# Regrouped score matmuls and PSUM bank use in the attention stream, with a PE mode-switch cost in the planner

A Trainium2 kernel in Tile, reviewed for correctness before it was run.

## The reference

~~~python
import math
import jax, jax.numpy as jnp
from jax import lax
import numpy as np
D_MODEL = 1024
BATCH = 1
SEQ = 512
DEPTH = 1
HEAD_DIM = 64
A_HEADS = 6
A_BRANCHES = ((128, 1), (512, 4), (2048, 16))
B_HEADS = 4
B_KEY_DIM = 32
B_VAL_DIM = 64
B_GATE_RANK = 16
B_GATE_TAU = 16.0
B_CHUNK = 16
C_HEADS = 6
C_BLOCK = 256
C_TOPK = 3
C_QCHUNK = 16
REL_BUCKETS = 32
REL_MAX_DIST = 2048
D_FF = 4 * D_MODEL
EPS = 1e-6
NEG_INF = -1e30
A_WIDTH = A_HEADS * HEAD_DIM
B_QK = B_HEADS * B_KEY_DIM
B_WIDTH = B_HEADS * B_VAL_DIM
C_WIDTH = C_HEADS * HEAD_DIM
MIX_WIDTH = A_WIDTH + B_WIDTH + C_WIDTH
IN_SIZES = (A_WIDTH, A_WIDTH, A_WIDTH, B_QK, B_QK, B_WIDTH, B_WIDTH, B_GATE_RANK, C_WIDTH, C_WIDTH, C_WIDTH)
IN_WIDTH = sum(IN_SIZES)
kernel_name = "hybrid_dilated_gla_moba_block"
def rmsnorm(x, w):
    xf = x.astype(jnp.float32)
    y = xf * lax.rsqrt(jnp.mean(xf * xf, axis=-1, keepdims=True) + EPS)
    return (y * w.astype(jnp.float32)).astype(x.dtype)
def rel_bucket(dist):
    n = jnp.maximum(dist, 0)
    exact = REL_BUCKETS // 2
    logv = jnp.log(jnp.maximum(n, 1).astype(jnp.float32) / exact) / math.log(REL_MAX_DIST / exact)
    large = jnp.minimum(exact + (logv * (REL_BUCKETS - exact)).astype(jnp.int32), REL_BUCKETS - 1)
    return jnp.where(n < exact, n, large)
def dilated_branch(q, k, v, bias_a, window, dilation):
    Bsz, S, H, Dh = q.shape
    L = S // dilation
    span = window // dilation
    blk = min(span, L)
    nb = -(-L // blk)
    Lp = nb * blk
    def sub(t):
        t = t.reshape(Bsz, L, dilation, H, Dh).transpose(0, 2, 1, 3, 4)
        t = jnp.pad(t, ((0, 0), (0, 0), (0, Lp - L), (0, 0), (0, 0)))
        return t.reshape(Bsz, dilation, nb, blk, H, Dh)
    def with_prev(t):
        prev = jnp.pad(t, ((0, 0), (0, 0), (1, 0), (0, 0), (0, 0), (0, 0)))[:, :, :-1]
        return jnp.concatenate([prev, t], axis=3)
    qb = sub(q)
    kc = with_prev(sub(k))
    vc = with_prev(sub(v))
    logits = jnp.einsum('brnqhe,brnkhe->brnhqk', qb, kc, preferred_element_type=jnp.float32) * (Dh ** -0.5)
    steps = jnp.arange(blk)[:, None] + blk - jnp.arange(2 * blk)[None, :]
    band = (steps >= 0) & (steps <= span)
    key_ok = (jnp.arange(nb)[:, None] * blk + jnp.arange(2 * blk)[None, :] - blk) >= 0
    mask = band[None] & key_ok[:, None, :]
    bias = bias_a[:, rel_bucket(steps * dilation)].astype(jnp.float32)
    logits = jnp.where(mask[None, None, :, None], logits + bias[None, None, None], NEG_INF)
    lse = jax.nn.logsumexp(logits, axis=-1)
    p = jnp.exp(logits - lse[..., None])
    out = jnp.einsum('brnhqk,brnkhe->brnqhe', p.astype(v.dtype), vc)
    out = out.reshape(Bsz, dilation, Lp, H, Dh)[:, :, :L].transpose(0, 2, 1, 3, 4).reshape(Bsz, S, H, Dh)
    lse = lse.transpose(0, 1, 2, 4, 3).reshape(Bsz, dilation, Lp, H)[:, :, :L].transpose(0, 2, 1, 3).reshape(Bsz, S, H)
    return out.astype(jnp.float32), lse
def dilated_attention(q, k, v, bias_a):
    outs, lses = [], []
    for window, dilation in A_BRANCHES:
        o, l = dilated_branch(q, k, v, bias_a, window, dilation)
        outs.append(o)
        lses.append(l)
    wts = jax.nn.softmax(jnp.stack(lses), axis=0)
    out = jnp.einsum('gbsh,gbshe->bshe', wts, jnp.stack(outs))
    return out.astype(q.dtype)
def gla(q, k, v, r, a_lr, w_a2, b_a, norm_w):
    f32 = jnp.float32
    Bsz, S, H, dk = q.shape
    dv = v.shape[-1]
    C = B_CHUNK
    N = S // C
    log_a = jax.nn.log_sigmoid((a_lr @ w_a2 + b_a).astype(f32)) / B_GATE_TAU
    def chunks(t):
        return t.astype(f32).reshape(Bsz, N, C, H, -1).transpose(0, 3, 1, 2, 4)
    qc = chunks(q) * (dk ** -0.5)
    kc = chunks(k)
    vc = chunks(v)
    b = jnp.cumsum(chunks(log_a.reshape(Bsz, S, H, dk)), axis=3)
    causal = jnp.tril(jnp.ones((C, C), dtype=bool))
    diff = b[..., :, None, :] - b[..., None, :, :]
    decay = jnp.exp(jnp.where(causal[:, :, None], diff, NEG_INF))
    attn = jnp.einsum('bhnic,bhnjc,bhnijc->bhnij', qc, kc, decay)
    o_intra = jnp.einsum('bhnij,bhnjv->bhniv', attn, vc)
    b_last = b[..., -1, :]
    u = jnp.einsum('bhnjc,bhnjv->bhncv', kc * jnp.exp(b_last[..., None, :] - b), vc)
    def step(state, inp):
        dec, uu = inp
        return dec[..., None] * state + uu, state
    _, s_prev = lax.scan(step, jnp.zeros((Bsz, H, dk, dv), f32),
                         (jnp.moveaxis(jnp.exp(b_last), 2, 0), jnp.moveaxis(u, 2, 0)))
    s_prev = jnp.moveaxis(s_prev, 0, 2)
    o_inter = jnp.einsum('bhnic,bhncv->bhniv', qc * jnp.exp(b), s_prev)
    o = (o_intra + o_inter).transpose(0, 2, 3, 1, 4).reshape(Bsz, S, H, dv)
    o = o * lax.rsqrt(jnp.mean(o * o, axis=-1, keepdims=True) + EPS)
    o = o.reshape(Bsz, S, H * dv) * norm_w.astype(f32) * jax.nn.silu(r.astype(f32))
    return o.astype(q.dtype)
def moba_attention(q, k, v, bias_c):
    f32 = jnp.float32
    Bsz, S, H, Dh = q.shape
    nblk = -(-S // C_BLOCK)
    Sp = nblk * C_BLOCK
    def pad(t):
        return jnp.pad(t, ((0, 0), (0, Sp - S), (0, 0), (0, 0))).transpose(0, 2, 1, 3)
    qp, kp, vp = pad(q), pad(k), pad(v)
    kb = kp.reshape(Bsz, H, nblk, C_BLOCK, Dh)
    vb = vp.reshape(Bsz, H, nblk, C_BLOCK, Dh)
    k_mean = jnp.mean(kb.astype(f32), axis=3)
    qblk = jnp.arange(Sp) // C_BLOCK
    past = jnp.arange(nblk)[None, :] < qblk[:, None]
    gate = jnp.where(past, jnp.einsum('bhsd,bhnd->bhsn', qp.astype(f32), k_mean), NEG_INF)
    topk = min(C_TOPK, nblk)
    _, idx = lax.top_k(gate, topk)
    valid = idx < qblk[None, None, :, None]
    n_q = Sp // C_QCHUNK
    qch = qp.reshape(Bsz, H, n_q, C_QCHUNK, Dh).transpose(2, 0, 1, 3, 4)
    idxch = idx.reshape(Bsz, H, n_q, C_QCHUNK, topk).transpose(2, 0, 1, 3, 4)
    valch = valid.reshape(Bsz, H, n_q, C_QCHUNK, topk).transpose(2, 0, 1, 3, 4)
    b_ix = jnp.arange(Bsz)[:, None, None, None]
    h_ix = jnp.arange(H)[None, :, None, None]
    scale = Dh ** -0.5
    nsel = topk * C_BLOCK
    def one_chunk(args):
        ci, qc_, idx_, val_ = args
        qpos = ci * C_QCHUNK + jnp.arange(C_QCHUNK)
        ksel = kb[b_ix, h_ix, idx_].reshape(Bsz, H, C_QCHUNK, nsel, Dh)
        vsel = vb[b_ix, h_ix, idx_].reshape(Bsz, H, C_QCHUNK, nsel, Dh)
        kpos = (idx_[..., None] * C_BLOCK + jnp.arange(C_BLOCK)).reshape(Bsz, H, C_QCHUNK, nsel)
        l_sel = jnp.einsum('bhqd,bhqkd->bhqk', qc_, ksel, preferred_element_type=f32) * scale
        l_sel = l_sel + bias_c[h_ix, rel_bucket(qpos[None, None, :, None] - kpos)].astype(f32)
        l_sel = jnp.where(jnp.repeat(val_, C_BLOCK, axis=-1), l_sel, NEG_INF)
        own = (ci * C_QCHUNK) // C_BLOCK
        kown = lax.dynamic_slice_in_dim(kp, own * C_BLOCK, C_BLOCK, axis=2)
        vown = lax.dynamic_slice_in_dim(vp, own * C_BLOCK, C_BLOCK, axis=2)
        d_own = qpos[:, None] - (own * C_BLOCK + jnp.arange(C_BLOCK))[None, :]
        l_own = jnp.einsum('bhqd,bhkd->bhqk', qc_, kown, preferred_element_type=f32) * scale
        l_own = jnp.where(d_own[None, None] >= 0, l_own + bias_c[:, rel_bucket(d_own)].astype(f32)[None], NEG_INF)
        p = jax.nn.softmax(jnp.concatenate([l_sel, l_own], axis=-1), axis=-1)
        out = (jnp.einsum('bhqk,bhqkd->bhqd', p[..., :nsel].astype(vsel.dtype), vsel)
               + jnp.einsum('bhqk,bhkd->bhqd', p[..., nsel:].astype(vown.dtype), vown))
        return out
    outs = lax.map(one_chunk, (jnp.arange(n_q), qch, idxch, valch))
    return outs.transpose(1, 0, 3, 2, 4).reshape(Bsz, Sp, H, Dh)[:, :S]
def hybrid_layer(x, norm1_w, w_in, w_a2, b_a, gla_norm_w, w_out, norm2_w, w_ff1, w_ff2, rel_bias):
    Bsz, S, _ = x.shape
    h = rmsnorm(x, norm1_w)
    proj = h @ w_in
    aq, ak, av, bq, bk, bv, br, ba, cq, ck, cv = jnp.split(proj, list(np.cumsum(IN_SIZES)[:-1]), axis=-1)
    def heads(t, n):
        return t.reshape(Bsz, S, n, -1)
    bias_a = rel_bias[:, :A_HEADS].T
    bias_c = rel_bias[:, A_HEADS:].T
    y_a = dilated_attention(heads(aq, A_HEADS), heads(ak, A_HEADS), heads(av, A_HEADS), bias_a)
    y_b = gla(heads(bq, B_HEADS), heads(bk, B_HEADS), heads(bv, B_HEADS), br, ba, w_a2, b_a, gla_norm_w)
    y_c = moba_attention(heads(cq, C_HEADS), heads(ck, C_HEADS), heads(cv, C_HEADS), bias_c)
    mix = jnp.concatenate([y_a.reshape(Bsz, S, A_WIDTH), y_b, y_c.reshape(Bsz, S, C_WIDTH)], axis=-1)
    x = x + mix @ w_out
    h2 = rmsnorm(x, norm2_w)
    x = x + jnp.square(jax.nn.relu(h2 @ w_ff1)) @ w_ff2
    return x
def setup_inputs(seed: int = 0) -> dict:
    key = jax.random.key(seed)
    ks = jax.random.split(key, 14)
    f32 = jnp.float32
    nrm = lambda k, shape, s: (jax.random.normal(k, shape, f32) * s)
    return {
        "x": nrm(ks[0], (BATCH, SEQ, D_MODEL), 1.0),
        "norm1_w": 1.0 + nrm(ks[1], (DEPTH, D_MODEL), 0.02),
        "w_in": nrm(ks[2], (DEPTH, D_MODEL, IN_WIDTH), D_MODEL ** -0.5),
        "gla_w_a2": nrm(ks[3], (DEPTH, B_GATE_RANK, B_QK), B_GATE_RANK ** -0.5),
        "gla_b_a": nrm(ks[4], (DEPTH, B_QK), 0.1),
        "gla_norm_w": 1.0 + nrm(ks[5], (DEPTH, B_WIDTH), 0.02),
        "w_out": nrm(ks[6], (DEPTH, MIX_WIDTH, D_MODEL), MIX_WIDTH ** -0.5),
        "norm2_w": 1.0 + nrm(ks[7], (DEPTH, D_MODEL), 0.02),
        "w_ff1": nrm(ks[8], (DEPTH, D_MODEL, D_FF), D_MODEL ** -0.5),
        "w_ff2": nrm(ks[9], (DEPTH, D_FF, D_MODEL), D_FF ** -0.5),
        "rel_bias": nrm(ks[10], (REL_BUCKETS, A_HEADS + C_HEADS), 0.2),
        "final_norm_w": 1.0 + nrm(ks[11], (D_MODEL,), 0.02),
    }
def reference(x, norm1_w, w_in, gla_w_a2, gla_b_a, gla_norm_w, w_out, norm2_w, w_ff1, w_ff2, rel_bias, final_norm_w):
    for i in range(DEPTH):
        x = hybrid_layer(x, norm1_w[i], w_in[i], gla_w_a2[i], gla_b_a[i], gla_norm_w[i], w_out[i],
                         norm2_w[i], w_ff1[i], w_ff2[i], rel_bias)
    return rmsnorm(x, final_norm_w)
_drawn_inputs = setup_inputs
def setup_inputs(seed=0):
    import zlib
    import numpy as np
    out = dict(_drawn_inputs(seed))
    spreads = {}
    factors = {'norm1_w': 3.58,
     'gla_b_a': 4.015,
     'gla_norm_w': 8.0,
     'norm2_w': 10.307,
     'final_norm_w': 8.026,
     'rel_bias': 3.944}
    for name, (base, spread) in spreads.items():
        noise = np.random.default_rng([zlib.crc32(name.encode()), seed]).standard_normal(out[name].shape)
        drawn = base * np.exp(spread * noise) if base else spread * noise
        out[name] = __import__('jax').numpy.asarray(drawn.astype(out[name].dtype))
    for name, factor in factors.items():
        out[name] = (out[name] * factor).astype(out[name].dtype)
    return out
~~~

## The kernel before

This version passed the check below.

Parts that the change does not touch are left out, as marked.

~~~python
import math
from contextlib import ExitStack
import numpy as np
import concourse.bass as bass
import concourse.tile as tile
from concourse import mybir
from concourse._compat import with_exitstack
F32 = mybir.dt.float32
F32R = mybir.dt.float32r
I32 = mybir.dt.int32
AF = mybir.ActivationFunctionType
OP = mybir.AluOpType
AX = mybir.AxisListType
S = 512
D = 1024
KT = D // 128
NT = S // 128
NB = S // 128
EPS = 1e-6
BIG = 1e30
LEVELS = (64, 32, 16, 8, 4, 2, 1)
KBS = ((2,), (1, 3), (0,))
KO = (3, 4, 0, 1, 2, 5, 6, 7)
TAU = 1.0 / 16.0
LC, LT, LW, LN, WARM = 1.0, 0.5, 1.0, 0.0, 9
BIGS, SLOTS, WPAIRS = 25, 52, 5
NC = 4
O_ORDER = (0, 1, 3, 5, 2, 4, 6)
PRODUCTS = ((0, "X", True, ((0, 0),)), (1, "Y", True, ((0, 0),)), (3, "Z", True, ((1, 1),)), (5, "Z", False, ((0, 1),)),
            (2, "X", False, ((0, 1),)), (4, "X", False, ((1, 1),)), (6, "X", False, ((1, 0),)))
class Op:
    def __init__(self, eng, method, args, kw):
        self.eng, self.method, self.args, self.kw = eng, method, args, kw
        self.out = args[0]
        outs = [args[0]]
        inner = [a for a in list(args[1:]) + [v for k, v in kw.items() if k != "accum_out"] if isinstance(a, bass.AP)]
        if kw.get("accum_out") is not None:
            outs.append(kw["accum_out"])
        if method == "tensor_tensor_reduce":
            outs.append(inner.pop())
        self.outs = [o.tensor.name for o in outs]
        self.ins = [a.tensor.name for a in inner] + (self.outs if "accum_op" in kw else [])
        n = 1
        for c in args[0].shape[1:]:
            n *= c
        if eng == "tensor":
            wide, long = inner[-1].dtype == F32, max(n, 250) / 2400
            if method != "matmul":
                self.cost = 0.109
            elif wide and inner[-1].shape[0] == 32:
                self.cost = 0.031
            elif wide:
                self.cost = 0.002 + max(n / 600 / (1 + (args[0].shape[0] == 64)), 0.21)
            elif inner[-1].shape[0] == 64:
                self.cost = max(n / 2260, 0.12) / 2
            else:
                self.cost = 0.0135 + long
        elif eng == "scalar":
            few = sum(a.shape[-1] == 1 and n > 4 for a in inner) + ("accum_out" in kw)
            self.cost = 0.09 + n / 1200 + 0.093 * few
        elif eng == "vector":
            many = method in ("tensor_scalar", "tensor_copy") and all(a.space == bass.MemoryType.SB for a in inner)
            rate = 0.52 if many else 6.25 if method == "reciprocal" else 1.04
            if method == "tensor_reduce":
                n = 512
            self.cost = 0.075 + n * rate / 1000
        elif eng == "gpsimd":
            self.cost = 0.15 + n * (0.9 if method == "memset" else 2.1) / 1000
        if method == "dma_start":
            self.cost = 0.9 if "accum_op" in kw else 0.06
            self.rate = 170e3 if "accum_op" in kw else 320e3
            self.size = 4 * n * args[0].shape[0]
class Engine:
    def __init__(self, name):
        self.name = name
    def __getattr__(self, method):
        return lambda *args, **kw: Op(self.name, method, args, kw)
class Any:
    def __init__(self, *ops, late=None):
        self.ops = ops
        self.late = late or {}
PE, ACT, DVE, POOL, SP = (Engine(n) for n in ("tensor", "scalar", "vector", "gpsimd", "sync"))
class Plan:
    LAT = 0.12
    def __init__(self, nc, resources):
        self.nc = nc
        self.clock = dict(tensor=0.0, scalar=0.0, vector=0.0, gpsimd=0.0, sync=0.0, dge=0.0, dma=0.0)
        self.ready = {}
        self.done = {}
        self.free = {k: [0.0] * n for k, n in resources.items()}
        self.streams = []
        self.now = 0.0
    def spawn(self, gen, prio=0):
        self.streams.append(dict(gen=gen, prio=prio, item=None, at=self.now, sent=None, n=len(self.streams)))
    def fire(self, key, t=None):
        self.done[key] = self.now if t is None else t
    def give(self, res):
        self.free[res].append(self.now)
    def start(self, op, at):
        return max([self.clock[op.eng], at] + [self.ready.get(n, 0.0) for n in op.ins])
    def issue(self, op, at):
        getattr(getattr(self.nc, op.eng), op.method)(*op.args, **op.kw)
        t = self.start(op, at)
        self.clock[op.eng] = end = t + op.cost
        if op.method == "dma_start":
            if "accum_op" in op.kw:
                self.clock["dma"] = max(self.clock["dma"], end + 1.0) + op.size / op.rate
                end = self.clock["dma"] + 3.0
            else:
                self.clock["dge"] = max(self.clock["dge"], t) + 0.47
                self.clock["dma"] = max(self.clock["dma"], self.clock["dge"] + 0.65) + op.size / op.rate
                end = self.clock["dma"] + 2.0
        for n in op.outs:
            self.ready[n] = max(self.ready.get(n, 0.0), end + self.LAT)
        return end
    def best(self, st):
        def end(o):
            return self.start(o, st["at"]) + o.cost + st["item"].late.get(o.eng, 0.0)
        return min(st["item"].ops, key=end) if isinstance(st["item"], Any) else st["item"]
    def run(self):
        while self.streams:
            cand, moved = None, False
            for st in list(self.streams):
                while True:
                    if st["item"] is None:
                        try:
                            moved = True
                            self.now = st["sent"] if st["sent"] is not None else st["at"]
                            st["item"] = st["gen"].send(st["sent"])
                        except StopIteration:
                            self.streams.remove(st)
                            break
                    it = st["item"]
                    if isinstance(it, tuple):
                        kind, key = it
                        if kind == "prio":
                            st["prio"] = key
                        elif kind == "delay":
                            st["at"] += key
                        elif kind == "wait":
                            if key not in self.done:
                                break
                            st["at"] = max(st["at"], self.done[key])
                        else:
                            if not self.free[key]:
                                break
                            t = min(self.free[key])
                            self.free[key].remove(t)
                            st["at"] = max(st["at"], t)
                        st["sent"], st["item"] = st["at"], None
                        continue
                    o = self.best(st)
                    first = o[0] if isinstance(o, list) else o
                    t = max(self.start(x, st["at"]) for x in (o if isinstance(o, list) else [o]))
                    if cand is None or (t, st["prio"], st["n"]) < cand[:3]:
                        cand = (t, st["prio"], st["n"], st, o)
# ... lines 157 to 163 left out
            t, _, _, st, o = cand
            end = 0.0
            for x in o if isinstance(o, list) else [o]:
                end = max(end, self.issue(x, t))
            st["item"], st["sent"] = None, end
@with_exitstack
def hybrid_block_kernel(ctx: ExitStack, tc: tile.TileContext, xT_d, x_d, w0_d, wv_d, wqk_d, wo_d, w1_d, w2_d,
                        nw_d, ba_d, wa2_d, gw_d, fw_d, rb_d, oh_d, cst_d, lm_d, out_d):
    nc = tc.nc
    consts = ctx.enter_context(tc.tile_pool(name="consts", bufs=1))
    wp = ctx.enter_context(tc.tile_pool(name="wp", bufs=BIGS))
    sp = ctx.enter_context(tc.tile_pool(name="sp", bufs=1))
    dr = ctx.enter_context(tc.tile_pool(name="dr", bufs=1, space=bass.MemoryType.DRAM))
    ps = ctx.enter_context(tc.tile_pool(name="ps", bufs=2, space=bass.MemoryType.PSUM))
    ctx.enter_context(tc.manual_schedule())
    BANKS = dict(mm=2, s=2, pt=2, o=1, g=1)
# ... lines 180 to 182 left out
    def slot(name, dt=F32, shape=(128, 512)):
        return sp.tile(list(shape), dt, name=name, tag="slot", bufs=SLOTS)
    def big(name, dt=F32, shape=(128, 1024)):
        return wp.tile(list(shape), dt, name=name, tag="big", bufs=BIGS)
    def small(name, shape):
        return sp.tile(list(shape), F32, name=name, tag="small_" + "_".join(map(str, shape)), bufs=16 if shape[1] <= 2 else 3)
    def bank(tag, name):
        return ps.tile([128, 512], F32, name=name, tag=tag, bufs=BANKS[tag])
# ... lines 191 to 197 left out
    nw = consts.tile([128, 2, KT], F32)
    nw2 = consts.tile([128, KT], F32)
    nnw = consts.tile([128, KT], F32)
    hsel = consts.tile([128, 4], F32)
    bav = consts.tile([128, 1], F32)
    ones = consts.tile([128, 128], F32)
    eps = consts.tile([128, 1], F32)
    rstd = consts.tile([128, NT], F32)
    nrstd = consts.tile([128, NT], F32)
    cst, smask, misc = slot("cst"), slot("smask"), slot("misc")
    ident, flip, bmask = cst[:, 0:128], cst[:, 128:256], cst[:, 256:512]
    rb, wa2, gw = misc[:, 0:128], misc[:, 128:256], misc[:, 256:512]
    lmask = slot("lmask", I32, (128, len(LEVELS), 64))
    oneh = [slot("oneh", shape=(128, 320)) for _ in range(2)]
    alT = slot("alT", shape=(128, 512))
    xT = [slot("xT") for _ in range(KT)]
    tab = dr.tile([12, 640], F32, name="tab")
# ... lines 215 to 220 left out
    VB = {}
    raws = {}
    def piece(key, src, n=1024):
        pieces.append((key, src, n))
    def fetch():
        for key, src, n in pieces:
# ... lines 227 to 245 left out
    def parts(key, src, n=1024):
# ... lines 247 to 252 left out
        if key[0] == units[0]:
            for c in (slice(0, 512), slice(512, 1024)):
                yield ACT.activation(hi[:, c], src[:, c], AF.Copy)
            for c in (slice(0, 512), slice(512, 1024)):
                yield DVE.tensor_tensor(lo[:, c], src[:, c], f32(hi[:, c]), op=OP.subtract)
            fire(("w", key))
            return
        if key == ("0", 0):
            for c in (slice(0, 272), slice(272, n)):
                yield DVE.tensor_copy(hi[:, c], src[:, c])
        else:
# ... lines 264 to 290 left out
    def fetch_v():
        for n, q, more in ((0, (0, 0), None), (1, (1, 0), None), (3, (0, 0), (0, 1)), (5, (1, 1), None), (4, (0, 1), (1, 1))):
            for ip in range(2):
                yield ("take", "rawv")
                yield ("take", "big")
                VB[n, ip] = t = big("wraw")
                yield SP.dma_start(t, wv_d[q[1], 2 * q[0] + ip])
                if more:
                    spawn(v_plus(n, ip, t, more), 3)
                else:
                    fire(("vB", n, ip))
# ... lines 302 to 314 left out
    def x_sums():
# ... lines 316 to 353 left out
        give("big")
    def o_plus(n, ip, t, qs):
        for q in qs:
            yield POOL.dma_start(t, wo_d[q[0], q[1], ip], accum_op=OP.add)
        VB["o", n, ip] = t
# ... lines 359 to 367 left out
    def fetch_o():
        for n, q, more in ((0, (0, 0), None), (1, (1, 0), None), (5, (1, 1), None), (4, (0, 1), ((1, 1),))):
            for ip in range(2):
                yield ("take", "rawo")
                yield ("take", "big")
                VB["o", n, ip] = t = big("wraw")
                yield SP.dma_start(t, wo_d[q[0], q[1], ip])
                if more:
                    spawn(o_plus(n, ip, t, more), 3)
                else:
                    fire(("oB", n, ip))
# ... lines 379 to 393 left out
    XS = {}
    units = [(i, c) for c in range(NC) for i in (1, 2)]
    quads = {}
    B = {}
# ... lines 398 to 540 left out
    def row_scale():
# ... lines 542 to 560 left out
        yield ("wait", "first")
        rps = bank("mm", "rps")
        yield PE.matmul(rps, ones, diag, start=True, stop=True)
        yield ACT.activation(R, rps, AF.Copy)
        yield DVE.tensor_scalar(Rn8.rearrange("p (n l) -> p n l", l=128),
# ... lines 566 to 569 left out
    def bias_table(oneh):
        yield ("wait", "R")
        for i in range(2):
            yield ("take", "s")
            vt = bank("s", "vt")
            yield PE.matmul(vt[:, :320], rb, oneh[i], start=True, stop=True)
            vals = slot("vals", shape=(12, 320))
            yield DVE.tensor_copy(vals, vt[:12, :320])
            give("s")
            yield POOL.dma_start(tab[:, i * 320:(i + 1) * 320], vals)
        fire("tab")
    vB = [slot(f"vB{i}", shape=(128, 2, 256)) for i in range(2)]
    vS = {}
    st = {}
    G = {}
    gated = [0, 0]
    mf, mh, ml = [None] * 4, [None] * 4, [None] * 4
    MS = {}
    def mix_out(k, src, res):
# ... lines 589 to 596 left out
        def blocks(n):
            if n in (2, 3):
                MS[n] = []
                for _ in range(2):
                    yield ("take", "big")
                    t = big("ms", F32R)
                    MS[n].append([t[:, j * 256:(j + 1) * 256] for j in range(4)])
            elif n not in MS:
                MS[n] = [[t[:, j] for t in [slot("ms", F32R, (128, 2, 256)) for _ in range(2)] for j in range(2)] for _ in range(2)]
        if i < 4:
# ... lines 607 to 633 left out
        if m < 3:
            yield ("prio", 2)
        t = slot("md", shape=(128, 2, 256))
        s, f = t[:, 0], t[:, 1]
        yield DVE.tensor_tensor(s, mf[m][:, 256:], hi_, op=OP.subtract)
# ... lines 639 to 643 left out
        yield from parts_of(2, s)
    acc_v = [bank("s", "av0"), bank("s", "av1"), bank("o", "av2"), bank("g", "av3")]
    acc_q = bank("pt", "bq")
    acc_k = bank("pt", "bk")
    for r in ("s", "s", "o", "g", "pt", "pt"):
        plan.free[r].pop()
    def first():
        for k in range(KT):
# ... lines 652 to 654 left out
            for i, (xx, ww) in enumerate(((xh[k], wh), (xl[k], wh), (xh[k], wl))):
                if i:
                    yield ("wait", (("xl", k), ("w", ("0", k)))[i - 1])
                kw = dict(start=(k == 0 and i == 0), stop=(k == KT - 1 and i == 2))
                yield ([PE.matmul(acc_v[t][:, :272], xx[:, t * 128:(t + 1) * 128], ww[:, :272], **kw) for t in range(NT)]
                       + [PE.matmul(acc_q, ww[:, 272:400], xx, **kw), PE.matmul(acc_k, ww[:, 400:528], xx, **kw)])
            give_w()
            if k == 5:
                fire("first6")
        fire("first")
    def gla():
# ... lines 666 to 674 left out
        yield ("take", "g")
        alps = bank("g", "alps")
        yield [PE.transpose(alps[:16, t * 128:(t + 1) * 128], alr[:, t, :], ident) for t in range(NT)]
        yield DVE.tensor_copy(alT[:16], alps[:16, :])
        give("g")
        yield ("take", "o")
        zps = bank("o", "zps")
        yield PE.matmul(zps, wa2, alT, start=True, stop=True)
        ab = slot("ab")
        la = slot("la")
# ... lines 685 to 699 left out
        fire("b")
        attn = [slot(f"attn{h}", shape=(128, NB, 128)) for h in range(4)]
        lev = {}
        spawn(levels(b, kB, qB, lev), 1)
        spawn(carry(b, kB, qB), 2)
        for h in range(4):
            yield POOL.memset(attn[h], 0.0)
        for l0 in range(0, len(LEVELS), 2):
            pair = list(enumerate(LEVELS))[l0:l0 + 2]
            for li, _ in pair:
                yield ("wait", ("lev", li))
            lp = []
            for r in ("s", "s", "pt", "pt"):
                yield ("take", r)
                lp.append(bank(r, "lp"))
            ops = []
            for i, (li, L) in enumerate(pair):
                kq = lev.pop(li)
                for n in range(NB):
                    for h in range(4):
                        c = kq[32 * h:32 * h + 32, n * 128:(n + 1) * 128]
                        o = lp[h][:, i * 256 + n * 64:i * 256 + (n + 1) * 64]
                        ops.append(PE.matmul(o.rearrange("p (m l) -> p m l", l=L), c,
                                             c.rearrange("p (m l) -> p m l", l=2 * L)[:, :, L:], start=True, stop=True))
            yield ops
            for i, (li, L) in enumerate(pair):
                give("lev")
                m = 64 // L
                mk = lmask[:, li, :].rearrange("p (m l) -> p m l", l=L)[:, None, :, :].to_broadcast([128, NB, m, L])
                for h, r in enumerate(("s", "s", "pt", "pt")):
                    o4 = attn[h].rearrange("p n (m l) -> p n m l", l=2 * L)[:, :, :, L:]
                    src = lp[h][:, i * 256:i * 256 + 256].rearrange("p (n m l) -> p n m l", n=NB, l=L)
                    if L >= 32:
                        for j in range(m):
                            rows = slice(2 * L * j, 2 * L * j + L)
                            yield ACT.activation(o4[rows, :, j], src[rows, :, j], AF.Copy)
                    else:
                        yield DVE.copy_predicated(o4, mk, src)
# ... lines 738 to 741 left out
        eq, dv, smk = st["gla"]
        oB = [slot(f"oB{i}", shape=(128, 2, 256)) for i in range(2)]
        ops, op_ = [], []
        for i in range(2):
            yield ("take", "pt")
            op_.append(bank("pt", "op"))
        for n in range(NB):
            o = op_[n // 2][:, n % 2 * 256:n % 2 * 256 + 256]
            vb = vB[n // 2][:, n % 2, :]
            if n:
                ops.append(PE.matmul(o, eq[:, n * 128:(n + 1) * 128], smk[n - 1], start=True, stop=False, skip_group_check=True))
            ops.extend(PE.matmul(o[:, h * 64:(h + 1) * 64], attn[h][:, n, :], vb[:, h * 64:(h + 1) * 64],
                                 start=(n == 0 and h == 0), stop=h == 3, skip_group_check=True) for h in range(4))
        yield ops
        for i in range(2):
            yield DVE.tensor_tensor(oB[i].rearrange("p t c -> p (t c)"), op_[i], dv[i].rearrange("p t c -> p (t c)"), op=OP.add)
# ... lines 758 to 770 left out
        for f in range(2):
            r = "pt"
            yield ("take", r)
            yp = bank(r, "yp")
            yield [PE.transpose(yp[:, t * 128:(t + 1) * 128], oB[t // 2][:, t % 2, f * 128:(f + 1) * 128], ident)
                   for t in range(NT)]
            spawn(mix_out(3 + f, yp, r), 1)
# ... lines 778 to 792 left out
    def carry(b, kB, qB):
# ... lines 794 to 806 left out
        yield ("take", "g")
        ktp = bank("g", "ktp")
        yield ([PE.transpose(ktp[:, n * 128:(n + 1) * 128], ek[:, n * 128:(n + 1) * 128], ident) for n in range(NB - 1)]
               + [PE.matmul(ktp[:, 384 + n * 4:388 + n * 4], qk[:, n * 128:(n + 1) * 128], hsel, start=True, stop=True,
                            skip_group_check=True) for n in range(NB)])
        kend = slot("kend")
        dg = small("dg", (128, 16))
        yield ACT.activation(kend[:, :384], ktp[:, :384], AF.Copy)
        yield ACT.activation(dg, ktp[:, 384:400], AF.Copy)
        give("g")
        dv = [slot("dv", shape=(128, 2, 256)) for _ in range(2)]
        for i in range(2):
            for j in range(2):
                n = 2 * i + j
                yield DVE.tensor_tensor(dv[i][:, j].rearrange("p (h v) -> p h v", h=4),
                                        vB[i][:, j].rearrange("p (h v) -> p h v", h=4),
                                        dg[:, n * 4:(n + 1) * 4, None].to_broadcast([128, 4, 64]), op=OP.mult)
        yield ("take", "g")
        yield ("take", "o")
        ups = [bank("g", "up"), bank("o", "up")]
        up = [ups[n // 2][:, n % 2 * 256:n % 2 * 256 + 256] for n in range(NB - 1)]
        yield [PE.matmul(up[n], kend[:, n * 128:(n + 1) * 128], vB[n // 2][:, n % 2, :], start=True, stop=True,
                         skip_group_check=True) for n in range(NB - 1)]
        s01, m01, s2m2 = (slot(x, shape=(128, 2, 256)) for x in ("s01", "m01", "s2m2"))
        sn, smk = [s01[:, 0], s01[:, 1], s2m2[:, 0]], [m01[:, 0], m01[:, 1], s2m2[:, 1]]
        for n in range(NB - 1):
            if n == 0:
                yield DVE.tensor_copy(sn[n], up[n])
            else:
                yield DVE.scalar_tensor_tensor(sn[n], sn[n - 1], dec[:, n:n + 1], up[n], op0=OP.mult, op1=OP.add)
                give("go"[n - 1])
            yield DVE.tensor_tensor(smk[n], sn[n], bmask, op=OP.mult)
        st["gla"] = (eq, dv, smk)
        fire("carry")
    def attention():
        yield ("wait", "tab")
        yield ("wait", "attn")
        for p in range(6):
            nb = []
            for e in range(2):
                nb.append(slot("nb"))
                yield SP.dma_start(nb[e], bass.AP(tensor=tab.tensor, offset=tab.offset + (2 * p + e) * 640, ap=[[1, 128], [1, 512]]))
            yield ("wait", ("qk", p))
            (qh, ql), (kh, kl) = st[p]
            P = []
            for e in range(2):
                A0, A1, A2 = slot("P0"), slot("P1"), slot("P2", shape=(128, 256))
                P.append([A1[:, 384:512], A2[:, 0:256], A1[:, 0:384], A0[:, 0:512]])
            for qbs in ((3,), (2, 0), (1,)):
                sps = []
                for e in range(2):
                    yield ("take", "s")
                    sps.append(bank("s", "sps"))
                ops, at, n0 = [], {}, 0
                for qb in qbs:
                    n = 128 * (qb + 1)
                    qs = slice(qb * 128, (qb + 1) * 128)
                    at[qb] = slice(n0, n0 + n)
                    for j, (qq, kk) in enumerate(((qh, kh), (ql, kh), (qh, kl))):
                        for e in range(2):
                            rows = slice(64 * e, 64 * e + 64)
                            ops.append(PE.matmul(sps[e][:, at[qb]], qq[rows, qs], kk[rows, :n], start=(j == 0), stop=(j == 2),
                                                 skip_group_check=True))
                    n0 += n
                yield ops
                for qb in qbs:
                    for e in range(2):
                        spawn(softmax(P[e][qb], sps[e][:, at[qb]], nb[e][:, 384 - 128 * qb:512], (p, e, qb), qb == qbs[-1]), 1)
            give("big")
            give("big")
            if p == 5:
                give("w")
                fire("scores")
            for kbs in KBS:
                for e in range(2):
                    spawn(turn(P[e], kbs, (p, e)), 0)
    turns = []
    def turn(P, kbs, key):
        for qb in range(min(kbs), NB):
            yield ("wait", (*key, qb))
        yield ("take", "pt")
        pt = bank("pt", "ptp")
        n = 0
        off = {}
        ops = []
        for kb in kbs:
            off[kb] = n
            for qb in range(kb, NB):
                ops.append(PE.transpose(pt[:, n:n + 128], P[qb][:, kb * 128:(kb + 1) * 128], flip))
                n += 128
        yield ops
        if key[0] == 5:
            turns.append(key)
            if len(turns) == 6:
                fire("turns")
        spawn(turned(pt, n, off, kbs, key), 1)
    def values():
        for ps_ in ((0, 1), (2, 3), (4,), (5,)):
            for p in ps_:
                yield ("wait", ("v", p // 3, NT - 1))
                for kbs in KBS:
                    for e in range(2):
                        yield ("wait", ("th", p, e, kbs))
            pos = []
            for r in "og"[:len(ps_)]:
                yield ("take", r)
                pos.append(bank(r, "po"))
            ops = []
            for p, po in zip(ps_, pos):
                for kbs in KBS:
                    th = [st.pop(("th", p, e, kbs))[0] for e in range(2)]
                    n = 0
                    for kb in kbs:
                        w_ = slice(n, n + 512 - 128 * kb)
                        n = w_.stop
                        for e in range(2):
                            rows = slice(64 * e, 64 * e + 64)
                            v = vS[p // 3, kb][:, p % 3 * 128 + 64 * e:p % 3 * 128 + 64 * e + 64]
                            ops.append(PE.matmul(po[rows, 128 * kb:], v, th[e][:, w_], start=(kb == 2), stop=(kb == 0),
                                                 skip_group_check=True))
            yield ops
            for p, po, r in zip(ps_, pos, "og"):
                spawn(mix_out(p if p < 3 else p + 2, po, r), 1)
    def softmax(P, s, nb, key, last):
        mn, z, rz = (small(x, (128, 1)) for x in ("mn", "z", "rz"))
        yield DVE.tensor_tensor_reduce(P, s, nb, 1.0, 3e38, OP.add, OP.min, mn)
        if last:
            give("s")
        yield ACT.activation(P, P, AF.Exp, bias=mn, scale=-1.0, accum_out=z)
        yield DVE.reciprocal(rz, z)
        yield Any(DVE.tensor_scalar(P, P, rz, None, op0=OP.mult), ACT.activation(P, P, AF.Copy, scale=rz),
                  late=dict(vector=LN))
        fire(key)
    def turned(pt, n, off, kbs, key):
        th = slot("th")
        yield Any(ACT.activation(th[:, :n], pt[:, :n], AF.Copy), DVE.tensor_copy(th[:, :n], pt[:, :n]),
                  late=dict(vector=late["copy"]))
        give("pt")
        st["th", *key, kbs] = (th, off)
        fire(("th", *key, kbs))
    def dense(acc, w, ah, al, first, last, ks=range(8), cols=slice(0, 512), k0=0):
        wh, wl = w
        ks = list(ks)
        for i, k in enumerate(ks):
            w_ = slice((k0 + i) * 128, (k0 + i + 1) * 128)
            yield [PE.matmul(acc, ww[:, w_], xx[:, cols], start=(first and i + j == 0),
                             stop=(last and i == len(ks) - 1 and j == 2))
                   for j, (ww, xx) in enumerate(((wh, ah[k]), (wh, al[k]), (wl, ah[k])))]
    def v_out(n, q, acc):
        b_, targets = next((p[1], p[3]) for p in PRODUCTS if p[0] == n)
        blk, g = targets[0]
        t = 2 * blk + q
        if (g, t) not in vS:
            v = vS[g, t] = slot("v")
            yield ACT.activation(v, acc, AF.Copy, scale=rstd[:, t:t + 1])
            done = n == 6
        else:
            v = vS[g, t]
            yield DVE.scalar_tensor_tensor(v, acc, (nrstd if g else rstd)[:, t:t + 1], v, op0=OP.mult, op1=OP.add)
            done = True
        if n == 6:
            give("mm")
        elif n == 5:
            give("og"[q])
        else:
            fire(("vread", b_, q))
        if not done:
            return
        fire(("v", g, t))
        cs = slice(g * 128, g * 128 + 128)
        sg, rg = (x[:, t % 2, cs] for x in gates[t // 2])
        yield ("prio", 2)
        yield DVE.tensor_scalar(sg, v[:, 384:], -1.0, 80.0, op0=OP.mult, op1=OP.min)
# ... lines 980 to 983 left out
    def v_proj():
        gates.extend(tuple(slot(x, shape=(128, 2, 256)) for x in ("sg", "rg")) for _ in range(2))
        bk = {}
        yield ("wait", "rstd")
        yield ("wait", "consts")
        for n, b_, first_, _ in PRODUCTS:
            for q in range(2):
                if n == 0:
                    yield ("take", "mm")
                    bk["X", q] = bank("mm", "vps")
                elif n == 1:
                    yield ("take", "og"[q])
                    bk["Y", q] = bk["Z", q] = bank("og"[q], "vps")
                else:
                    key = ("vread", "Y" if n == 3 else b_, q)
                    yield ("wait", key)
                    plan.done.pop(key)
                acc = bk[b_, q]
                ts = slice(q * 128, q * 128 + 128)
                if n in (2, 3, 4, 5):
                    yield ("wait", ("xs", n))
                for ip in range(2):
                    yield ("wait", ("w", ("v", n, ip)))
                    wh, wl = loaded["v", n, ip]
                    for i in range(2):
# ... lines 1009 to 1011 left out
                        else:
                            k, tok = (m if n == 0 else 4 + m), (256 if n == 6 else 0)
                            ah, al = (x[k][:, tok:tok + 256] for x in (xh, xl))
                        ws = slice(i * 512, i * 512 + 512)
                        yield [PE.matmul(acc, aa[:, ts], ww[:, ws], start=first_ and m + j == 0, stop=(m == 3 and j == 2),
                                         skip_group_check=True) for j, (aa, ww) in enumerate(((ah, wh), (al, wh), (ah, wl)))]
                    if q:
# ... lines 1019 to 1037 left out
    def k_out(p, acc):
# ... lines 1039 to 1045 left out
        yield ("wait", ("q", p))
        st[p].append((k2[:, 0], k2[:, 1]))
        fire(("qk", p))
    def qk_proj(p):
        for i, out in enumerate((q_out, k_out)):
            yield ("wait", ("w", ("qk", p, i)))
            yield ("take", "mm")
            acc = bank("mm", "qkps")
            yield from dense(acc, loaded.pop(("qk", p, i)), xh, xl, True, True)
            give_w()
            spawn(out(p, acc), 0.5)
    gates = []
    def gate(i):
        sg, rg = gates[i]
        y, d = (slot(x, shape=(128, 2, 256)) for x in ("y", "d"))
        yield ACT.activation(sg, sg, AF.Exp)
        yield ACT.activation(y, sg, AF.Ln, bias=1.0)
# ... lines 1063 to 1066 left out
        G[i] = rg.rearrange("p t c -> p (t c)")
        if len(G) == 2:
            fire("G")
    x3 = {}
# ... lines 1071 to 1073 left out
    ssq = {}
    def square_sum(t, half, cols=slice(0, 512), more=False):
        q = small("ssq", (128, 1))
        second = t in ssq
        if not second:
            ssq[t] = small("m", (128, 1))
        xs_ = x3[t, half][:, cols]
        if more or cols.start:
            yield DVE.tensor_tensor_reduce(slot("junk")[:, cols], xs_, xs_, 1.0, 0.0, OP.mult, OP.add, q)
        else:
            yield ACT.activation(slot("junk")[:, cols], xs_, AF.Square, accum_out=q)
        if second:
            yield ("wait", ("ssq0", t))
            plan.done.pop(("ssq0", t))
            yield DVE.scalar_tensor_tensor(ssq[t], q, 1.0 / D, ssq[t], op0=OP.mult, op1=OP.add)
            fire((("ssq0" if more else "ssq"), t))
        else:
            yield DVE.tensor_scalar(ssq[t], q, 1.0 / D, EPS, op0=OP.mult, op1=OP.add)
            fire(("ssq0", t))
    def inv_rms(t, last=False):
        yield ("wait", ("ssq", t))
        plan.done.pop(("ssq", t))
        m = ssq.pop(t)
        y, tmp = (small(x, (128, 1)) for x in ("y", "tmp"))
        if last:
            yield ACT.activation(y, m, AF.Abs_reciprocal_sqrt)
        else:
# ... lines 1101 to 1124 left out
    def y_out(t, half, y):
# ... lines 1126 to 1132 left out
        yield ("take", r)
        pt = bank(r, "yps")
        yield [PE.transpose(pt[:, i * 128:(i + 1) * 128], y0[:, i * 128:(i + 1) * 128], ident) for i in range(4)]
        ts = slice(t % 2 * 128, t % 2 * 128 + 128)
        src = [pt[:, i * 128:(i + 1) * 128] for i in range(4)]
        if t % 2 == 0:
# ... lines 1139 to 1156 left out
    def y_parts():
        spare = []
        def parts_of(n, src):
            if n == 6 or n == 4:
                yield ("take", "big")
                pair = [big("yp", F32R, (128, 4, 256))]
                if n == 6:
                    yield ("take", "big")
                    pair.append(big("yp", F32R, (128, 4, 256)))
                pair = [[t[:, 0:2], t[:, 2:4]] for t in pair]
            else:
                pair = [[new("yp", F32R) for _ in range(2)] for _ in range(2)]
            if n == 4:
                pair.append([new("yp", F32R) for _ in range(2)])
            for ip in range(2):
                yield from split(pair[0][ip], pair[1][ip], src[ip])
# ... lines 1173 to 1195 left out
    def out_proj():
        bk = {}
        def part(n, q, ms):
            b_ = {1: "Y", 3: "Z", 5: "Z"}.get(n, "X")
            if ms[0] == 0:
                if n == 0:
                    yield ("take", "mm")
                    bk["X", q] = bank("mm", "ops")
                elif n == 1:
                    yield ("take", "s")
                    bk["Y", q] = bank("s", "ops")
                elif n == 3:
                    yield ("take", "pt")
                    bk["Z", q] = bank("pt", "ops")
                else:
                    key = ("oread", b_, q)
                    yield ("wait", key)
                    plan.done.pop(key)
            acc = bk[b_, q]
            ts = slice(q * 128, q * 128 + 128)
            for m in ms:
                yield ("wait", ("w", ("o", n, m // 2)))
# ... lines 1218 to 1222 left out
                else:
                    ah, al = (x[m] for x in MS[n])
                ws = slice(m % 2 * 512, m % 2 * 512 + 512)
                if (n, m) == (1, 3):
                    for j, (aa, ww) in enumerate(((ah, wh), (ah, wl), (al, wh))):
                        yield PE.matmul(acc, aa[:, ts], ww[:, ws], start=False, stop=(j == 2), skip_group_check=True)
                    continue
                yield [PE.matmul(acc, aa[:, ts], ww[:, ws], start=n in (0, 1, 3) and m + j == 0, stop=(m == 3 and j == 2),
# ... lines 1231 to 1255 left out
    A = {}
    FIRST = dict(X=("s", "s"), Y=("pt", "pt"), Z=("mm", "mm"))
    TAGS = {1: dict(X=("mm", "mm"), Y=("pt", "pt"), Z=("s", "s")), 2: dict(X=("o", "g"), Y=("pt", "pt"), Z=("s", "s"))}
# ... lines 1259 to 1290 left out
    def a_parts(c):
# ... lines 1292 to 1331 left out
        yield from parts_of(6, a22)
    def last_add(q, acc, cols, end):
        t = 2 + q
        yield DVE.tensor_tensor(x3[t, 0][:, cols], x3[t, 0][:, cols], acc[:, cols], op=OP.add)
# ... lines 1336 to 1547 left out
def kernel(x, norm1_w, w_in, gla_w_a2, gla_b_a, gla_norm_w, w_out, norm2_w, w_ff1, w_ff2, rel_bias, final_norm_w):
# ... lines 1549 to 1577 left out
    for name, arr in ins.items():
        arr = np.ascontiguousarray(arr)
        arrays[f"in_{name}"] = arr
        args.append(nc.dram_tensor(f"in_{name}", arr.shape, mybir.dt.from_np(arr.dtype), kind="ExternalInput").ap())
    args.append(nc.dram_tensor("out_0", (512, 1024), F32, kind="ExternalOutput").ap())
# ... lines 1583 to 1587 left out
~~~

## The change

The planner now charges `SWITCH` microseconds whenever consecutive tensor-engine instructions change array tiling, so schedules that batch alike matmuls come out ahead. To make such batches larger, the attention stream computes query blocks 2, 0 and 1 of pairs 1 to 4 in one list. Both heads' 256-column scores for block 1 share one PSUM bank, taken from "g" for those pairs and from "s" for pairs 0 and 5. The softmax streams return each bank through a small shared counter once its last reader has issued.

~~~diff
--- before.py
+++ after.py
@@ -22,8 +22,9 @@
 KBS = ((2,), (1, 3), (0,))
 KO = (3, 4, 0, 1, 2, 5, 6, 7)
 TAU = 1.0 / 16.0
 LC, LT, LW, LN, WARM = 1.0, 0.5, 1.0, 0.0, 9
+SWITCH = 0.2
 BIGS, SLOTS, WPAIRS = 25, 52, 5
 NC = 4
 O_ORDER = (0, 1, 3, 5, 2, 4, 6)
 PRODUCTS = ((0, "X", True, ((0, 0),)), (1, "Y", True, ((0, 0),)), (3, "Z", True, ((1, 1),)), (5, "Z", False, ((0, 1),)),
@@ -42,9 +43,11 @@
         self.ins = [a.tensor.name for a in inner] + (self.outs if "accum_op" in kw else [])
         n = 1
         for c in args[0].shape[1:]:
             n *= c
+        self.mode = None
         if eng == "tensor":
+            self.mode = inner[-1].shape[0] in (32, 64), args[0].shape[0] in (32, 64)
             wide, long = inner[-1].dtype == F32, max(n, 250) / 2400
             if method != "matmul":
                 self.cost = 0.109
             elif wide and inner[-1].shape[0] == 32:
@@ -89,8 +92,9 @@
         self.done = {}
         self.free = {k: [0.0] * n for k, n in resources.items()}
         self.streams = []
         self.now = 0.0
+        self.mode = None
     def spawn(self, gen, prio=0):
         self.streams.append(dict(gen=gen, prio=prio, item=None, at=self.now, sent=None, n=len(self.streams)))
     def fire(self, key, t=None):
         self.done[key] = self.now if t is None else t
@@ -100,9 +104,13 @@
         return max([self.clock[op.eng], at] + [self.ready.get(n, 0.0) for n in op.ins])
     def issue(self, op, at):
         getattr(getattr(self.nc, op.eng), op.method)(*op.args, **op.kw)
         t = self.start(op, at)
-        self.clock[op.eng] = end = t + op.cost
+        end = t + op.cost
+        if op.mode:
+            end += SWITCH * (self.mode not in (None, op.mode))
+            self.mode = op.mode
+        self.clock[op.eng] = end
         if op.method == "dma_start":
             if "accum_op" in op.kw:
                 self.clock["dma"] = max(self.clock["dma"], end + 1.0) + op.size / op.rate
                 end = self.clock["dma"] + 3.0
@@ -851,28 +859,43 @@
             P = []
             for e in range(2):
                 A0, A1, A2 = slot("P0"), slot("P1"), slot("P2", shape=(128, 256))
                 P.append([A1[:, 384:512], A2[:, 0:256], A1[:, 0:384], A0[:, 0:512]])
-            for qbs in ((3,), (2, 0), (1,)):
+            for qbs in ((3,), (2, 0), (1,)) if p not in (1, 2, 3, 4) else ((3,), (2, 0, 1)):
                 sps = []
                 for e in range(2):
                     yield ("take", "s")
                     sps.append(bank("s", "sps"))
+                more = None
+                if 1 in qbs:
+                    more = sps[0]
+                    if len(qbs) > 1:
+                        yield ("take", "g")
+                        more = bank("g", "sps")
+                    else:
+                        give("s")
                 ops, at, n0 = [], {}, 0
                 for qb in qbs:
                     n = 128 * (qb + 1)
                     qs = slice(qb * 128, (qb + 1) * 128)
-                    at[qb] = slice(n0, n0 + n)
+                    for e in range(2):
+                        at[qb, e] = more[:, e * 256:e * 256 + 256] if qb == 1 else sps[e][:, n0:n0 + n]
                     for j, (qq, kk) in enumerate(((qh, kh), (ql, kh), (qh, kl))):
                         for e in range(2):
                             rows = slice(64 * e, 64 * e + 64)
-                            ops.append(PE.matmul(sps[e][:, at[qb]], qq[rows, qs], kk[rows, :n], start=(j == 0), stop=(j == 2),
+                            ops.append(PE.matmul(at[qb, e], qq[rows, qs], kk[rows, :n], start=(j == 0), stop=(j == 2),
                                                  skip_group_check=True))
                     n0 += n
                 yield ops
+                left = [2]
                 for qb in qbs:
                     for e in range(2):
-                        spawn(softmax(P[e][qb], sps[e][:, at[qb]], nb[e][:, 384 - 128 * qb:512], (p, e, qb), qb == qbs[-1]), 1)
+                        free = None
+                        if qb == 1:
+                            free = ("g" if len(qbs) > 1 else "s", left)
+                        elif qb in (0, 3):
+                            free = ("s", [1])
+                        spawn(softmax(P[e][qb], at[qb, e], nb[e][:, 384 - 128 * qb:512], (p, e, qb), free), 1)
             give("big")
             give("big")
             if p == 5:
                 give("w")
@@ -930,9 +953,11 @@
     def softmax(P, s, nb, key, last):
         mn, z, rz = (small(x, (128, 1)) for x in ("mn", "z", "rz"))
         yield DVE.tensor_tensor_reduce(P, s, nb, 1.0, 3e38, OP.add, OP.min, mn)
         if last:
-            give("s")
+            last[1][0] -= 1
+            if not last[1][0]:
+                give(last[0])
         yield ACT.activation(P, P, AF.Exp, bias=mn, scale=-1.0, accum_out=z)
         yield DVE.reciprocal(rz, z)
         yield Any(DVE.tensor_scalar(P, P, rz, None, op0=OP.mult), ACT.activation(P, P, AF.Copy, scale=rz),
                   late=dict(vector=LN))
~~~

## The check

The check is the build for the chip, then a run in the instruction-level simulator with its race detector on. The run must end, and the outputs must be finite and agree with the reference within bounds. The ways it can end:

A. it passes
B. a data race: two accesses to the same memory (SBUF, PSUM or DRAM) that nothing orders, a PSUM bank conflict among them
C. a semaphore race: a wait that different increments can meet, or an increment or clear that is not ordered with a wait and can change what the wait sees
D. deadlock or hang: instructions wait on each other for ever, whether the build finds the cycle, the simulator stops, or the run times out
E. NaN or inf turns up in an output or on the way
F. wrong values: finite, but they differ from the reference by more than the check allows
G. a read of memory that was never written or still holds another tile's data, or an access out of bounds
H. the build refuses the kernel: no space, an operand or instruction that the hardware rules do not allow, or a check of the builder such as low-precision accumulation
I. the chip stops the program with an error

## The review, before the run

**Planner.** `op.mode` is a two-element tuple for every tensor op, so `if op.mode` holds for all of them and for nothing else. `SWITCH` changes only estimated times. The issue order can shift, but each stream's takes and waits still constrain it.

**Shapes.** For `qb == 1`, n is 256. `more[:, e * 256:e * 256 + 256]` fills one 512-column bank with two disjoint halves. P[e][1] is `A2[:, 0:256]` and the bias slice is `nb[e][:, 256:512]`, so all widths agree. Blocks 2 and 0 keep columns 0:384 and 384:512 of `sps[e]`.

**Bank counts.**
- Group (3,): takes two "s"; each e returns one through its own `[1]`.
- Group (2, 0, 1): takes two "s" and one "g". Block 0 returns one "s" per head. Block 1 returns "g" once, after both heads decrement the shared `left = [2]`.
- Group (1,) for pairs 0 and 5: takes two "s", gives one back at once, and returns the other after both readers. `sps[1]` is never written there, so it should claim no slot.
- Block 2 carries no give and relies on being read before block 0, as it did before.

**Deadlock.** Attention now holds two "s" while it waits for "g". `values` waits for its `th` keys before it takes "o" and "g", so it holds nothing attention must feed. `v_proj` holds "g" until product 5. Its weights need "big" slots, and attention returns some of those only at the end of a pair. That cycle cannot be fully excluded from the lines shown. Leaving out pairs 0 and 5 suggests that builds were tried.

**Readers.** Both block-1 softmax streams read the shared bank on VectorE, after all six matmuls. Tile tracks that dependency.

**Accumulation groups in the shared bank.** This place deserves the least trust. The emission is `for j ...: for e in range(2): ops.append(PE.matmul(at[qb, e], ..., start=(j == 0), stop=(j == 2), skip_group_check=True))`. For block 1 the six matmuls into one bank run in this order:

1. j0 e0, start: clears the bank's bits, writes qh·kh into columns 0:256 and sets their bits.
2. j0 e1, start: clears the whole bank's bits again, including columns 0:256, then writes columns 256:512.
3. j1 e0, no start: the bits of 0:256 are clear, so ql·kh overwrites qh·kh.
4. j1 e1: adds correctly.
5. j2 e0: adds qh·kl to ql·kh.
6. j2 e1: adds correctly.

Head e=0 therefore ends with ql·kh + qh·kl and has lost the dominant product. The Trainium skill's PSUM page says that a starting matmul clears written-bits over the whole 2 KiB bank on the quadrants it writes, so two open groups there cannot both start.

The old code was safe because each head had its own `sps[e]`. Blocks 2 and 0 shared a bank but ran one after the other, with `qb` as the outer loop.

The kernel already depends on bank-wide clearing. In `gla`, `start=(n == 0 and h == 0)` leaves heads 1 to 3 of block 0 to overwrite through cleared bits in a reused "pt" bank. `skip_group_check=True` silences the group check that could have objected.

The damage is large and finite. In all six pairs the even head's logits for query block 1 reduce to split residuals plus bias. Half the heads for 128 of the 512 tokens then get softmax weights nearly independent of content. Nothing overflows, since the min/exp normalisation still works.

**Second concern.** e=0 and e=1 use partitions 0:64 and 64:128, which are different row tiles, and now write the same bank and quadrants back to back. The same page reports a bank collision on hardware for that. `levels` avoids it with one `lp[h]` bank per row tile. A detector that models row-tile concurrency could report this first.

**Chances:** A 6%, B 11%, C 1%, D 7%, E 1%, F 69%, G 2%, H 2%, I 1%.

Forecast: F.

## The result

The version failed with a data race.

~~~text
PsumBankConflict: PSUM bank conflict (core 0): PE WRITE(sps_1275) and the earlier PE WRITE(sps_1275) both use PSUM bank 0, partitions 0-31, and nothing orders them: the earlier instruction is PE instruction #565 and engine PE is only synchronized with PE instructions through #555. PSUM collision: two Tensor Engine matmuls from different row tiles (stationary operands at SBUF partitions 0 and 64, tiling mode 64x128) write the same PSUM bank quadrant (partitions 0-127 and 0-127) without ordering. The PE array runs different row tiles of one tiling mode concurrently; on trn2 this is NRT error 1004 (PSUM_COLLISION) at 4 or more fp32 columns per matmul and silently wrong sums at 1-2 columns. Order the two with a semaphore wait, or put them on different banks. (neuron-cc's scheduler fences such pairs, in a pass concourse does not run; Tile serializes the accesses to each PSUM bank.)
Prior Instruction I-1280 :  PE Matmult wait:S[DVE_49]>=190 out=[dt.float32@sps_1275_set:[[512, 128], [1, 256]]] in=[dt.float32r@k2_590_set:[[1024, 64], [1, 256]], dt.float32r@q2_524_set+128:[[1024, 64], [1, 128]]] start_tensor_calc=True stop_tensor_calc=False tile_size=(64, 128) tile_position=(0, 0) 
Current Instruction I-1281 :  PE Matmult out=[dt.float32@sps_1275_set+256:[[512, 128], [1, 256]]] in=[dt.float32r@k2_590_set+65536:[[1024, 64], [1, 256]], dt.float32r@q2_524_set+65664:[[1024, 64], [1, 128]]] start_tensor_calc=True stop_tensor_calc=False tile_size=(64, 128) tile_position=(64, 0) 
~~~

## The repair

A later version passed the same check. Against the failing version:

~~~diff
--- before.py
+++ after.py
@@ -854,52 +854,45 @@
             for e in range(2):
                 nb.append(slot("nb"))
                 yield SP.dma_start(nb[e], bass.AP(tensor=tab.tensor, offset=tab.offset + (2 * p + e) * 640, ap=[[1, 128], [1, 512]]))
             yield ("wait", ("qk", p))
             (qh, ql), (kh, kl) = st[p]
             P = []
             for e in range(2):
                 A0, A1, A2 = slot("P0"), slot("P1"), slot("P2", shape=(128, 256))
                 P.append([A1[:, 384:512], A2[:, 0:256], A1[:, 0:384], A0[:, 0:512]])
-            for qbs in ((3,), (2, 0), (1,)) if p not in (1, 2, 3, 4) else ((3,), (2, 0, 1)):
-                sps = []
+            for qbs in ((3, ), (2, 0, 1)) if p in (1, 2, 3, 4) else ((3,), (2, 0), (1,)):
+                apart = len(qbs) > 1 and 1 in qbs
+                sps, sps1 = [], []
                 for e in range(2):
                     yield ("take", "s")
                     sps.append(bank("s", "sps"))
-                more = None
-                if 1 in qbs:
-                    more = sps[0]
-                    if len(qbs) > 1:
-                        yield ("take", "g")
-                        more = bank("g", "sps")
-                    else:
-                        give("s")
+                    if apart:
+                        yield ("take", "og"[e])
+                        sps1.append(bank("og"[e], "sps"))
                 ops, at, n0 = [], {}, 0
                 for qb in qbs:
                     n = 128 * (qb + 1)
                     qs = slice(qb * 128, (qb + 1) * 128)
                     for e in range(2):
-                        at[qb, e] = more[:, e * 256:e * 256 + 256] if qb == 1 else sps[e][:, n0:n0 + n]
+                        at[qb, e] = sps1[e][:, :n] if apart and qb == 1 else sps[e][:, n0:n0 + n]
                     for j, (qq, kk) in enumerate(((qh, kh), (ql, kh), (qh, kl))):
                         for e in range(2):
                             rows = slice(64 * e, 64 * e + 64)
                             ops.append(PE.matmul(at[qb, e], qq[rows, qs], kk[rows, :n], start=(j == 0), stop=(j == 2),
                                                  skip_group_check=True))
-                    n0 += n
+                    if not (apart and qb == 1):
+                        n0 += n
                 yield ops
-                left = [2]
+                last = [x for x in qbs if not (apart and x == 1)][-1]
                 for qb in qbs:
                     for e in range(2):
-                        free = None
-                        if qb == 1:
-                            free = ("g" if len(qbs) > 1 else "s", left)
-                        elif qb in (0, 3):
-                            free = ("s", [1])
+                        free = "og"[e] if apart and qb == 1 else "s" if qb == last else None
                         spawn(softmax(P[e][qb], at[qb, e], nb[e][:, 384 - 128 * qb:512], (p, e, qb), free), 1)
             give("big")
             give("big")
             if p == 5:
                 give("w")
                 fire("scores")
             for kbs in KBS:
                 for e in range(2):
                     spawn(turn(P[e], kbs, (p, e)), 0)
@@ -948,21 +941,19 @@
                             ops.append(PE.matmul(po[rows, 128 * kb:], v, th[e][:, w_], start=(kb == 2), stop=(kb == 0),
                                                  skip_group_check=True))
             yield ops
             for p, po, r in zip(ps_, pos, "og"):
                 spawn(mix_out(p if p < 3 else p + 2, po, r), 1)
     def softmax(P, s, nb, key, last):
         mn, z, rz = (small(x, (128, 1)) for x in ("mn", "z", "rz"))
         yield DVE.tensor_tensor_reduce(P, s, nb, 1.0, 3e38, OP.add, OP.min, mn)
         if last:
-            last[1][0] -= 1
-            if not last[1][0]:
-                give(last[0])
+            give(last)
         yield ACT.activation(P, P, AF.Exp, bias=mn, scale=-1.0, accum_out=z)
         yield DVE.reciprocal(rz, z)
         yield Any(DVE.tensor_scalar(P, P, rz, None, op0=OP.mult), ACT.activation(P, P, AF.Copy, scale=rz),
                   late=dict(vector=LN))
         fire(key)
     def turned(pt, n, off, kbs, key):
         th = slot("th")
         yield Any(ACT.activation(th[:, :n], pt[:, :n], AF.Copy), DVE.tensor_copy(th[:, :n], pt[:, :n]),
                   late=dict(vector=late["copy"]))
~~~

## Which parts matter

Each of these was run through the same check:

- only the part of the repair at lines 863 to 864 (from `for qbs in ((3,), (2, 0), (1,)) if p not in (1, 2, 3, 4) else ((3,), (`) of the failing version: failed with a data race, as before
- the repair without its part at lines 868 to 875 (from `more = None`) of the failing version: was refused by the build ("IndexError: list index out of range /   line 1605, in kernel: hybrid_block_kernel(tc, *args) /   line 1540, in hybrid_block_kernel: plan.run()")
- the repair without its part at lines 957 to 959 (from `last[1][0] -= 1`) of the failing version: was refused by the build ("IndexError: string index out of range /   line 1602, in kernel: hybrid_block_kernel(tc, *args) /   line 1537, in hybrid_block_kernel: plan.run()")

## Why

**Cause.** The fault is the sharing of one PSUM bank by both heads of query block 1. For every group that contains block 1, the change sets `more = sps[0]`, or `more = bank("g", "sps")` for pairs 1 to 4. It then places both heads in that bank:

`at[qb, e] = more[:, e * 256:e * 256 + 256] if qb == 1 else sps[e][:, n0:n0 + n]`

The matmuls take their operands from `rows = slice(64 * e, 64 * e + 64)`. Head 0 therefore has its stationary operand `qq[rows, qs]` at SBUF partitions 0 to 63, and head 1 at 64 to 127. These are two row tiles of the PE array. Both outputs cover all 128 partitions, so they meet in every quadrant of the bank. Disjoint columns do not help, because a collision is judged by bank and quadrant.

**How the message arises.** The loop emits, for each `j`, head 0 and then head 1, and `yield ops` issues the list back to back. The first two entries for block 1 match the message:
- I-1280 reads q2 at offset 128, the start of `qs` for qb = 1. It uses tile position (0, 0), writes 256 columns at offset 0, and has start true and stop false, so j = 0 and e = 0.
- I-1281 reads q2 at 65664 = 64 × 1024 + 128, uses tile position (64, 0) and writes at +256, so j = 0 and e = 1.

I-1281 carries no wait in the printed text. The detector says the earlier write is PE instruction #565, while PE is synchronized only through #555. Program order on PE is not enough for this pair, because row tiles of one tiling mode run concurrently. The remaining four matmuls of block 1 keep alternating row tiles in the same bank, but the run stopped at the first pair.

Before the change each head had its own `sps[e]`, so a bank received only one row tile.

**What the repair does.** It restores that property. When `apart` holds, each head takes its own extra bank with `yield ("take", "og"[e])`, and block 1 goes to `sps1[e][:, :n]`. Otherwise block 1 uses `sps[e]`. This is a cure: the two row tiles no longer write one bank. It also removes the second fault that the review worked out, in which the second `start` clears the first head's written-bits.

The other repair lines are bookkeeping for the new banks. `if not (apart and qb == 1): n0 += n`, `last = ...`, `free = ...` and `give(last)` keep the columns and bank returns consistent.

**What the partial runs show.**
- The part at lines 863 to 864 alone failed with a data race as before. It rewrites the loop header and prepares `apart`, but placement is unchanged.
- Without the part at lines 868 to 875, `sps1` is never filled and the build stops with an IndexError.
- Without the part at lines 957 to 959, `last[1]` indexes a one-letter string and the build stops.

The last two runs show that the rest of the repair depends on those parts. They do not test the race.

`SWITCH`, `self.mode` and the grouping `(2, 0, 1)` for pairs 1 to 4 all remain in the passing version, so none of them is the fault by itself.

**Not settled.** The message does not name the pair `p`. In code order pair 0's group `(1,)` is the first to share a bank. The message also says "Tile serializes the accesses to each PSUM bank", yet no wait was placed here. The kernel enters `tc.manual_schedule()`, and nothing shown tells whether that is the reason. Wrong values from the cleared bits are not run.

## On a chip

Yes, it would do harm: the Trainium skill's PSUM page reports as measured that two TensorE writes from different row tiles of one tiling mode into one bank and quadrant raise error 1004 at 4 or more fp32 columns, and these matmuls write 256. By the same page's rule on starting matmuls, head 0 would also lose its first product even if the writes were ordered.

## The review in hindsight

The review named the cause but chose another letter. Under "Second concern" it says that e=0 and e=1 "are different row tiles, and now write the same bank and quadrants back to back", which is the fault reported. It gave B 11% and F 69%.

The step that went wrong is the weight given to "A detector that models row-tile concurrency could report this first." The sentence is right, but it was left as a minor possibility. The check runs with its race detector on, its letter B includes a PSUM bank conflict, and a conflict found during the run comes before any comparison of outputs. The six-step trace also assumed that the block-1 matmuls run strictly one after another.

The code showed the conditions for it: `rows = slice(64 * e, 64 * e + 64)` on the stationary operand, one bank `more` for both heads, 256 columns each, and adjacent entries of one list with no explicit wait between them. Whether Tile would add a wait is not visible in the code shown.

The written-bits argument itself follows the PSUM rule, but that fault never got the chance to show. One slip: the `lp[h]` banks cited as the safe pattern are in `gla`, not in `levels`.

## What to carry to other kernels

When a change packs two matmul outputs into one PSUM bank, check where the stationary operands start in SBUF. Stationary operands of 64 rows at partitions 0 and 64 are different row tiles, which in one tiling mode can run concurrently, so such writes to the same bank and quadrants need a wait or an explicit drain between them, or separate banks, even at disjoint columns. Check separately whether two accumulation groups are open there at once, since each start clears the written-bits of the whole bank on the quadrants it writes, and a semaphore between the writes does not change that. When two faults share a line, ask which one the check meets first: here the conflict stopped the run before any values were compared.
